# A change to a kernel

A Trainium2 kernel in Tile. Each change is traced through the code before it is run; then its result is given, and at the end why.

## The inputs

From the reference program:

~~~python
D_MODEL = 2048
BATCH = 1
SEQ = 256
DEPTH = 1
DEC_BATCH = 1
DEC_SEQ = 64
PAST_LEN = 128
CHUNK = 64
Q_BLOCK = 128
EPS = 1e-6
NEG = -1e30
N_BRANCH = 4
BRANCH_W = D_MODEL // 4
HEAD_D = 64
H_A = BRANCH_W // HEAD_D
H_B = BRANCH_W // HEAD_D
N_PREV_CHUNKS = 8
B_REACH = N_PREV_CHUNKS * CHUNK
REL_CLIP = 256
H_C = BRANCH_W // (2 * HEAD_D)
T5_BUCKETS = 32
T5_MAX_DIST = 512
H_D = BRANCH_W // HEAD_D
MLA_NOPE = 64
MLA_ROPE = 32
MLA_V = 64
Q_LORA = 3 * D_MODEL // 16
KV_LORA = D_MODEL // 16
ROPE_THETA = 10000.0
MLA_SCALE = (MLA_NOPE + MLA_ROPE) ** -0.5
IN_WIDTHS = (3 * BRANCH_W, 3 * BRANCH_W, 3 * BRANCH_W, Q_LORA + KV_LORA + MLA_ROPE,
             N_BRANCH * BRANCH_W, N_BRANCH * D_MODEL)
D_IN = sum(IN_WIDTHS)
SPLIT_POINTS = tuple(int(c) for c in np.cumsum(IN_WIDTHS)[:-1])
kernel_name = 'hybrid_streaming_encoder_step'
_first_inputs = setup_inputs
_narrow_inputs = setup_inputs
~~~

The reference program's inputs, by name, type and shape:

~~~text
x_prompt: float32 [1, 256, 2048]
x_sample: float32 [1, 64, 2048]
cache_sb_k: float32 [1, 1, 128, 8, 64]
cache_sb_v: float32 [1, 1, 128, 8, 64]
cache_band_k: float32 [1, 1, 128, 8, 64]
cache_band_v: float32 [1, 1, 128, 8, 64]
cache_diff_k: float32 [1, 1, 128, 4, 2, 64]
cache_diff_v: float32 [1, 1, 128, 4, 128]
cache_mla_ckv: float32 [1, 1, 128, 128]
cache_mla_krope: float32 [1, 1, 128, 32]
norm_pre: float32 [1, 2048]
norm_post: float32 [1, 2048]
w_in: float32 [1, 2048, 15392]
band_bias: float32 [1, 513, 8]
t5_table: float32 [32, 4]
diff_lambda: float32 [1, 4, 64]
diff_subln: float32 [1, 128]
mla_q_norm: float32 [1, 384]
mla_w_q_up: float32 [1, 384, 768]
mla_kv_norm: float32 [1, 128]
mla_w_kv_up: float32 [1, 128, 1024]
w_branch: float32 [1, 4, 512, 2048]
w_out: float32 [1, 2048, 2048]
~~~

## The kernel

This version passes the check below. Parts that the changes do not touch are left out, as marked.

~~~python
import math
from contextlib import ExitStack
import numpy as np
import concourse.bass as bass
import concourse.tile as tile
from concourse import mybir
from concourse._compat import with_exitstack
F32 = mybir.dt.float32
F32R = mybir.dt.float32r
AF = mybir.ActivationFunctionType
OP = mybir.AluOpType
AX = mybir.AxisListType
D = 2048
KC = D // 128
SP = 256
SS = 64
T = SP + SS
PAST = 128
EPS = 1e-6
NEG = -1e30
DIN = 15392
COL_A, COL_B, COL_C, COL_D, COL_G, COL_M = 0, 1536, 3072, 4608, 5152, 7200
MLA_SCALE = 96.0 ** -0.5
LAM_INIT = 0.8 - 0.6 * math.exp(-0.0)
NCP = 192
C_TRI, C_MD, C_MS, C_CS, C_OH = 0, 128, 384, 512, 832
NCE = 1216
def make_consts():
# ... lines 29 to 44 left out
    cq = np.concatenate([np.tile(cos, (8, 1)), np.tile(sin, (8, 1))], axis=1).astype(np.float32)
# ... lines 46 to 53 left out
def hybrid_streaming_kernel(ctx, tc, ins, outs):
    nc = tc.nc
    ctx.enter_context(tc.manual_schedule())
    PSUM = bass.MemoryType.PSUM
    def flat(ap, spec):
        return ap.rearrange(spec)
# ... lines 60 to 69 left out
    def rows(ap):
        names = "l b s" + "".join(" d%d" % i for i in range(len(ap.shape) - 3))
        tail = " ".join("d%d" % i for i in range(len(ap.shape) - 3))
        return ap.rearrange(f"{names} -> (l b s) ({tail})")
    O = {k: v if len(v.shape) == 2 else rows(v) for k, v in outs.items() if k not in ("xp", "xs")}
    CKT = {"A": ins["sb_k_t"], "B": ins["band_k_t"], "C": ins["diff_k_t"]}
    CV = {"A": rows(ins["cache_sb_v"]), "B": rows(ins["cache_band_v"]), "C": rows(ins["cache_diff_v"])}
    OUTK = {"A": "o_sb_k_t", "B": "o_band_k_t", "C": "o_diff_k_t"}
    OUTV = {"A": ("sb_v_p", "sb_v_s"), "B": ("band_v_p", "band_v_s"), "C": ("diff_v_p", "diff_v_s")}
    cpool = ctx.enter_context(tc.tile_pool(name="cpool", bufs=1))
    wpool = ctx.enter_context(tc.tile_pool(name="wpool", bufs=1))
    xpool = ctx.enter_context(tc.tile_pool(name="xpool", bufs=1))
    sgpool = ctx.enter_context(tc.tile_pool(name="sgpool", bufs=1))
    dpool = ctx.enter_context(tc.tile_pool(name="dpool", bufs=1, space=bass.MemoryType.DRAM))
    psm = ctx.enter_context(tc.tile_pool(name="psm", bufs=2, space=PSUM))
    psa = ctx.enter_context(tc.tile_pool(name="psa", bufs=4, space=PSUM))
    turn = [0]
    def new_pm():
        turn[0] ^= 1
        return psm.tile([128, 2, 512], F32, name="pm", tag=f"pm{turn[0]}", bufs=1)
    def spare_pm():
        return psm.tile([128, 2, 512], F32, name="sp", tag=f"pm{turn[0] ^ 1}", bufs=1)
    def att():
        return psa.tile([128, 512], F32, name="att", tag="att", bufs=4)
    ppool_ctx = ExitStack()
    ppool = ppool_ctx.enter_context(tc.tile_pool(name="ppool", bufs=1))
    xf = ppool.tile([128, KC, T + 1], F32, name="xf")
    xsq = ppool.tile([128, KC, T], F32, name="xsq")
    cp = cpool.tile([128, NCP], F32, name="cp")
    ident, sel = cp[:, 0:128], cp[:, 128:192]
    wkr = ppool.tile([128, KC, 32], F32, name="wkr")
    nrm = cpool.tile([128, 24], F32, name="nrm")
    npost = nrm[:, 0:16]
    def load_x(a, b, q=nc.sync, r=slice(0, 128)):
        q.dma_start(xf[r, a:b, :], ins["x_t"][r, a:b, :])
    eps = cpool.tile([128, 1], F32, name="eps")
    nc.gpsimd.memset(eps, EPS)
    warm = cpool.tile([128, 1], F32, name="warm")
    ones = cpool.tile([128, 128], F32, name="ones")
    nc.gpsimd.memset(ones, 1.0)
    spin = spare_pm()[:, 0]
    for _ in range(8):
        nc.tensor.matmul(spin[:, 0:128], ones, ones, start=True, stop=True)
    xhi = xpool.tile([128, KC, T], F32R, name="xhi", tag="xhi")
    xlo = xpool.tile([128, KC, T], F32R, name="xlo", tag="xlo")
    gate = xpool.tile([128, 4, 4, T], F32, name="gate", tag="gate")
    rstat = cpool.tile([128, 8], F32, name="rstat")
    rbc = cpool.tile([128, 2, T], F32, name="rbc")
    def rb(n, i=0, rows=slice(0, 128), cols=slice(0, T)):
        w = cols.stop - cols.start
        r = rbc[rows, i:i + 1, cols]
        return r[:, 0] if n == 1 else r.to_broadcast([rows.stop - rows.start, n, w])
    def scaled(out, ps, n, i=0, rows=slice(0, 128), cols=slice(0, T)):
        nc.vector.tensor_tensor(out, ps, rb(n, i, rows, cols), op=OP.mult)
    NRAW, NHL = 4, 4
    units = []
    def std_unit(src, kn, cols, mm, post=None):
        units.append(dict(src=src, kn=kn, cols=cols, mm=mm, post=post))
    def emit_load(u):
        load_part(nc.sync, u, 0, u["kn"])
    def load_part(q, u, k0, k1, c0=0, c1=None, r=slice(0, 128)):
        kn, c = u["kn"], u["cols"]
        if "raw" not in u:
            u["raw"] = wpool.tile([128, 1024], F32, name="raw", tag="raw", bufs=NRAW)
        raw = u["raw"][:, :kn * c].rearrange("p (k c) -> p k c", k=kn)
        src = u["src"].rearrange("(k p) c -> p k c", p=128)
        q.dma_start(raw[r, k0:k1, c0:c1], src[r, k0:k1, c0:c1])
    def hi_part(u, a, b):
        if "hi" not in u:
            u["hi"] = wpool.tile([128, 1024], F32R, name="whi", tag="whi", bufs=NHL)
            u["lo"] = wpool.tile([128, 1024], F32R, name="wlo", tag="wlo", bufs=NHL)
        nc.scalar.activation(u["hi"][:, a:b], u["raw"][:, a:b], AF.Copy)
    def lo_part(u, a, b):
        nc.vector.tensor_tensor(u["lo"][:, a:b], u["raw"][:, a:b], u["hi"][:, a:b].bitcast(F32), op=OP.subtract)
    def emit_split(u):
        n = u["kn"] * u["cols"]
        hi = wpool.tile([128, 1024], F32R, name="whi", tag="whi", bufs=NHL)
        raw = u["raw"][:, :n]
        lo = wpool.tile([128, 1024], F32R, name="wlo", tag="wlo", bufs=NHL)
        h, l = hi[:, :n], lo[:, :n]
        if u.get("perm"):
            raw = raw.rearrange("p (h t c) -> p t h c", t=2, c=64)
            h = h.rearrange("p (t h c) -> p t h c", t=2, c=64)
            l = l.rearrange("p (t h c) -> p t h c", t=2, c=64)
        nc.scalar.activation(h, raw, AF.Copy)
        nc.vector.tensor_tensor(l, raw, h.bitcast(F32), op=OP.subtract)
        u["hi"], u["lo"] = hi, lo
    def mm3(out, wh, wl, xh, xl, first, last):
        nc.tensor.matmul(out, wh, xh, start=first, stop=False)
        nc.tensor.matmul(out, wh, xl, start=False, stop=False)
        nc.tensor.matmul(out, wl, xh, start=False, stop=last)
    def group(wsrc, r0, c0, KN, xh, xl, post, x0=0, pers=4, cols=256):
        box = {}
        assert pers * cols == 1024
        def mk(j):
            def mm(u):
                if j == 0:
                    box["ps"] = new_pm()
                ps = box["ps"]
                h = u["hi"].rearrange("p (k c) -> p k c", c=cols)
                l = u["lo"].rearrange("p (k c) -> p k c", c=cols)
                for kk in range(pers):
                    k = j * pers + kk
                    for m in range(cols // 128):
                        mm3(ps[:, m, :T], h[:, kk, m * 128:(m + 1) * 128], l[:, kk, m * 128:(m + 1) * 128],
                            xh()[:, x0 + k, :], xl()[:, x0 + k, :], k == 0, k == KN - 1)
            return mm
        for j in range(KN // pers):
            last = j == KN // pers - 1
            std_unit(wsrc[r0 + j * pers * 128:r0 + (j + 1) * pers * 128, c0:c0 + cols], pers, cols, mk(j),
                     (lambda: post(box["ps"])) if last else None)
            units[-1]["left"] = KN // pers - 1 - j if j else 0
    XH, XL = (lambda: xhi), (lambda: xlo)
    def win(c0, post):
        group(w_in, 0, c0, KC, XH, XL, post)
    later = []
    slot = [0]
    def step(gens, active=None):
        for g in list(gens if active is None else gens[:active]):
            if g[1] > slot[0]:
                continue
            try:
                w = next(g[0])
                g[1] = slot[0] + (w or 1)
            except StopIteration:
                gens.remove(g)
    def spare_ok(most):
        return slot[0] >= len(units) or 0 < units[slot[0]].get("left", 0) <= most
    def pair(*gens):
        live = [dict(gen=g, due=0, bar=None) for g in gens]
# ... lines 200 to 221 left out
        def append(self, g):
            super().append([g, 0])
    light, heavy = Queue(), Queue()
    def defer(fn, n=2):
        later.append([slot[0] + n, fn])
    def run_background():
        for e in list(later):
            if e[0] <= slot[0]:
                later.remove(e)
                e[1]()
        step(light)
        if slot[0] >= M["last_q"]:
            step(heavy, 1)
    R = {}
    p1_ctx = ExitStack()
    def open_phase1():
        p1 = p1_ctx.enter_context(tc.tile_pool(name="p1", bufs=1))
        R["p1"] = p1
        ce = p1.tile([128, C_OH], F32, name="ce")
        nc.scalar.dma_start(ce, ins["ce"][:, 0:C_OH])
        oh = p1.tile([128, 384], F32, name="oh", tag="bp", bufs=2)
        nc.scalar.dma_start(oh, ins["ce"][:, C_OH:NCE])
        R["oh"] = oh
        R["ce"] = ce
        cq = p1.tile([128, 2, T], F32, name="cq", tag="vt", bufs=1)
        nc.scalar.dma_start(cq, ins["cq"].rearrange("p (o t) -> p o t", o=2))
        R["cq"] = cq
        R["trr"] = p1.tile([128, 256], F32R, name="trr")
        mdz = p1.tile([128, 256], F32, name="mdz")
        nc.gpsimd.memset(mdz, 0.0)
        nc.gpsimd.memset(mdz[0:64, 192:256], NEG)
        R["mdz"] = mdz
        sm = p1.tile([128, 64], F32, name="smallp")
        R["sm"] = sm
        nc.gpsimd.tensor_copy(sm[:, 0:5], nrm[:, 16:21])
        dl = ins["diff_lambda"].rearrange("l i d -> (l i d)")
        lv = p1.tile([128, 256], F32, name="lv", tag="lv")
        nc.scalar.dma_start(lv, bass.AP(tensor=dl.tensor, offset=dl.offset, ap=[[0, 128], [1, 256]]))
        R["lv"] = lv
        tab = p1.tile([128, 4], F32, name="tab")
        nc.gpsimd.memset(tab, 0.0)
        nc.scalar.dma_start(tab[0:32, :], ins["t5_table"])
        R["tab"] = tab
        scr = dpool.tile([128, 12, 384], F32, name="scr")
        R["scr"] = scr
        bb = ins["bb"]
        nc.scalar.dma_start(scr[:, 0:8, :], bass.AP(tensor=bb.tensor, offset=bb.offset,
                                                    ap=[[0, 128], [384, 8], [1, 384]]))
    def setup_small():
        yield 6
        sm, p1 = R["sm"], R["p1"]
        lv = R["lv"].rearrange("p (a b d) -> p a b d", a=2, b=2)
        pr = p1.tile([128, 2, 64], F32, name="lvp", tag="lvp")
        nc.vector.tensor_tensor(pr, lv[:, :, 0, :], lv[:, :, 1, :], op=OP.mult)
        nc.vector.tensor_reduce(sm[:, 8:10], pr, axis=AX.X, op=OP.add)
        nc.scalar.activation(sm[:, 10:12], sm[:, 8:10], AF.Exp)
        nc.vector.tensor_tensor(sm[:, 12:13], sm[:, 11:12], sm[:, 10:11], op=OP.subtract)
        nc.vector.tensor_scalar(sm[:, 13:14], sm[:, 12:13], -LAM_INIT, None, op0=OP.add)
        nc.vector.memset(sm[:, 14:15], 1.0)
        nc.vector.tensor_copy(sm[64:128, 14:15], sm[64:128, 13:14])
        nc.vector.tensor_scalar(sm[:, 15:16], sm[:, 4:5], 1.0 - LAM_INIT, None, op0=OP.mult)
        nc.scalar.activation(R["trr"][:, 0:128], R["ce"][:, C_TRI:C_TRI + 128], AF.Copy)
        nc.scalar.activation(R["trr"][:, 128:256], ones, AF.Copy)
        yield
        ps = att()
        nc.tensor.matmul(ps[0:4, :384], R["tab"], R["oh"], start=True, stop=True)
        t5 = p1.tile([4, 384], F32, name="t5", tag="t0", bufs=2)
        nc.vector.tensor_copy(t5, ps[0:4, :384])
        t5d = dpool.tile([4, 384], F32, name="t5d")
        nc.gpsimd.dma_start(t5d, t5)
        t = t5d[0]
        nc.gpsimd.dma_start(R["scr"][:, 8:12, :], bass.AP(tensor=t.tensor, offset=t.offset,
                                                          ap=[[0, 128], [384, 4], [1, 384]]))
    def toeplitz(dst, h, c0, n, r=128):
        s = R["scr"][0, h]
        nc.gpsimd.dma_start(dst, bass.AP(tensor=s.tensor, offset=s.offset + 127 + c0,
                                         ap=[[12 * 384 - 1, r], [1, n]]))
    def load_bias(heads):
        p1 = R["p1"]
        bp = p1.tile([128, 2, 256], F32, name="bp", tag="bp", bufs=2)
        bs = p1.tile([128, 192], F32, name="bs", tag="bs", bufs=2)
# ... lines 303 to 311 left out
    def copy_on(i, out, in_):
        if i % 2 == 0:
            nc.vector.tensor_copy(out, in_)
        else:
            nc.scalar.activation(out, in_, AF.Copy)
    def qblk(q, p):
        return q[:, p, 256:384]
    def softmax_front(S, SSp, bias, bsamp, scale, z, mx, st):
        for j in range(2):
            b = bias[j]
            nc.vector.tensor_tensor_reduce(z[:, j * 384:j * 384 + 128], S[j][:, 0:128], b[:, 128:256], scale, -3e38,
                                           OP.add, OP.max, mx[:, 2 * j:2 * j + 1])
            nc.vector.tensor_tensor_reduce(z[:, j * 384 + 128:j * 384 + 384], S[j][:, 128:384], b, scale, -3e38,
                                           OP.add, OP.max, mx[:, 2 * j + 1:2 * j + 2])
        SSp, zs = SSp
        nc.vector.tensor_tensor_reduce(zs, SSp, bsamp, scale, -3e38, OP.add, OP.max, mx[:, 4:5])
        nc.vector.tensor_scalar(mx[:, 5:10], mx[:, 0:5], -1.0, None, op0=OP.mult)
        for c, (a, b) in enumerate(BLK):
            nc.scalar.activation(z[:, a:b], z[:, a:b], AF.Exp, bias=mx[:, 5 + c:6 + c], accum_out=st[:, c:c + 1])
    BLK = ((0, 128), (128, 384), (384, 512), (512, 768), (768, 960))
    def pv64(z, v, vc, n, p):
        o = att()
        for blk, (a, b), first in ((0, (0, 256), True), (1, (128, 256), False), (2, (256, 320), True),
                                   (3, (256, 320), False)):
            for j in range(2):
                nc.tensor.matmul(o[64 * j:64 * j + 64, a:b], v[:, blk, vc + 64 * j:vc + 64 * j + 64], z[j][blk],
                                 start=first, stop=not first)
        put(n, p, o[:, :T])
    done = {}
    def put(n, m, o):
        if done.get(("g", n, m)):
            nc.vector.tensor_tensor(gate[:, n, m, :], o, gate[:, n, m, :], op=OP.mult)
        else:
            nc.scalar.activation(gate[:, n, m, :], o, AF.Copy)
        done[("o", n, m)] = True
    def gate_post(n, m0):
        def post(ps):
            s = R["p1"].tile([128, 2, T], F32, name="sg1", tag="vt", bufs=1)
# ... lines 350 to 367 left out
    def transposes_pt(z, p):
        p1 = R["p1"]
        zt = p1.tile([128, 1024], F32, name="zt", tag="t1", bufs=2)
# ... lines 371 to 374 left out
        else:
            tps = [att(), att()]
            ts = att()[:, 0:256].rearrange("p (a c) -> p a c", a=2)
        for j, tp in enumerate(tps):
            for b in range(3):
                nc.tensor.transpose(tp[:, b * 128:(b + 1) * 128], z[:, j * 384 + b * 128:j * 384 + (b + 1) * 128], ident)
        nc.tensor.transpose(ts[:, 0], z[:, 832:960], ident)
        nc.tensor.transpose(ts[:, 1], z[:, 768:896], ident)
        for j, tp in enumerate(tps):
            copy_on(j, zt[:, j * 384:(j + 1) * 384], tp[:, :384])
        copy_on(1, zt[:, 768:1024].rearrange("p (a c) -> p a c", a=2), ts)
        return zt
    def attn_softmax(kind, n, hf, p, q, k, v, bias_heads=None):
        p1 = R["p1"]
        if kind == "D":
            yield 2
        if bias_heads is not None:
            bp, bsamp = load_bias(bias_heads)
            bias = [bp[:, 0], bp[:, 1 if len(bias_heads) > 1 else 0]]
        else:
            bias = [R["mdz"]] * 2
            bsamp = R["mdz"][:, 0:192]
        z = p1.tile([128, 1024], F32, name="z", tag="t0", bufs=2)
        mx = p1.tile([128, 16], F32, name="mx", tag="mx", bufs=4)
        st = p1.tile([128, 16], F32, name="st", tag="st", bufs=4)
        yield 0, 1
        if p == 0:
            sp = spare_pm()
            S = [sp[:, 0], sp[:, 1]]
        else:
            S = [att(), att()]
        if kind == "D":
            for j in range(2):
                qh = q[:, 2 * p + j, :]
                nc.tensor.matmul(S[j][:, 0:128], qh[:, 0:128], k[:, j, 0:128], start=True, stop=True)
                nc.tensor.matmul(S[j][:, 128:384], qh[:, 128:256], k[:, j, 0:256], start=True, stop=True)
            scale = MLA_SCALE
        else:
            for a, n_k in ((0, 128), (128, 256)):
                for j in range(2):
                    r = slice(64 * j, 64 * j + 64)
                    nc.tensor.matmul(S[j][:, a:a + n_k], q[r, p, a:a + 128], k[r, p, 0:n_k], start=True, stop=True)
            scale = 1.0
        yield 0, 0
# ... lines 419 to 455 left out
        zt = p1.tile([128, 1024], F32, name="zt", tag="t1", bufs=2)
# ... lines 457 to 471 left out
        oc = p1.tile([128, 2, T], F32, name="oc", tag="t2", bufs=2)
# ... lines 473 to 479 left out
    def rnorm(r, sq, n):
        ps = att()
        nc.tensor.matmul(ps[:, :T], ones, sq, start=True, stop=True)
        nc.scalar.activation(r, ps[:, :T], AF.Sqrt, bias=eps, scale=1.0 / n)
        nc.vector.reciprocal(r, r)
    def rnorm_front(sq, n):
        ps = att()
        rs = R["p1"].tile([128, 8], F32, name="rs", tag="rs", bufs=4)
        for t, a in enumerate((0, 128, 192)):
            nc.tensor.matmul(ps[:, 2 * t:2 * t + 2], sq[:, a:a + 128], ones[:, 0:2], start=True, stop=True)
        nc.scalar.activation(rs[:, 0:6], ps[:, 0:6], AF.Sqrt, bias=eps, scale=1.0 / n)
        nc.vector.reciprocal(rs[:, 0:6], rs[:, 0:6])
        return rs
    def rnorm_back(rs):
        ps = att()
        for t, a in enumerate((0, 128, 192)):
            nc.tensor.transpose(ps[:, a:a + 128], rs[:, 2 * t:2 * t + 1].to_broadcast([128, 128]), ident)
        return ps[:, :T]
    def attn_stick(n, hf, p, q, k, v):
        p1 = R["p1"]
        t0 = p1.tile([128, 1024], F32, name="a0", tag="t0", bufs=2)
        t1 = p1.tile([128, 1024], F32, name="a1", tag="t1", bufs=2)
        t2 = p1.tile([128, 1024], F32, name="a2", tag="t2", bufs=2)
        yield 0, 1
        if p == 0:
            sp = spare_pm()
            S = [sp[:, 0], sp[:, 1], sp[:, :, 384:512]]
        else:
            S = [att(), att(), None]
        for kb, a, b in ((0, 0, 256), (128, 256, 384)):
            for j in range(2):
                r = slice(64 * j, 64 * j + 64)
                nc.tensor.matmul(S[j][:, a:b], k[r, p, kb:kb + 128], q[r, p, kb:256], start=True, stop=True)
        yield 0, 0
        if p:
            S[2] = att()[:, 0:256].rearrange("p (a c) -> p a c", a=2)
        nc.tensor.matmul(S[2][:, 0], k[:, p, 256:384], qblk(q, p), start=True, stop=True)
        nc.tensor.matmul(S[2][:, 1], k[:, p, 320:448], qblk(q, p), start=True, stop=True)
        def into(t):
            pr = t[:, 0:768].rearrange("p (b j c) -> p j b c", b=3, j=2)
            return [(pr[:, j], S[j][:, 0:384].rearrange("p (b c) -> p b c", b=3)) for j in range(2)] + [
                (t[:, 768:1024].rearrange("p (a c) -> p a c", a=2), S[2])]
        for (o2, s), (o1, _) in zip(into(t2), into(t1)):
            nc.scalar.activation(o2, s, AF.Relu)
            nc.scalar.activation(o1, s, AF.Relu, scale=-1.0)
        yield 1
        nc.vector.tensor_tensor(t0, t1, t2, op=OP.add)
        nc.scalar.preload_act_table_set("natural_log_exp_and_others")
        nc.scalar.activation(t0, t0, AF.Exp, scale=-1.0)
        nc.scalar.activation(t0, t0, AF.Ln, bias=1.0)
        yield 3
        nc.vector.tensor_tensor(t2, t2, t0, op=OP.add)
        nc.vector.tensor_tensor(t1, t1, t0, op=OP.add)
        def mask(t):
            md = R["ce"][:, C_MD:C_MD + 384]
            for a, b in ((0, 256), (512, 896)):
                nc.vector.tensor_tensor(t[:, a:b], t[:, a:b], md[:, 0:b - a], op=OP.mult)
        mask(t2)
        yield 1
        while M.get("split"):
            yield 1
        M["split"] = True
        parts = ((0, 512), (512, 1024))
        hl = [[sgpool.tile([128, b - a], F32R, name=nm, tag="sg", bufs=4) for a, b in parts] for nm in ("lh", "ll")]
        for h, (a, b) in zip(hl[0], parts):
            nc.scalar.activation(h, t2[:, a:b], AF.Copy)
        yield 1
        for h, l, (a, b) in zip(*hl, parts):
            nc.vector.tensor_tensor(l, t2[:, a:b], h.bitcast(F32), op=OP.subtract)
        yield 2
        L = [att(), att()]
        tri, one = R["trr"][:, 0:128], R["trr"][:, 128:256]
        for g in range(2):
            for i, h in enumerate(hl):
                nc.tensor.matmul(L[g], tri, h[g], start=i == 0, stop=False)
        for i, h in enumerate(hl):
            nc.tensor.matmul(L[0][:, 256:512], one, h[1][:, 0:256], start=False, stop=i == 1)
            nc.tensor.matmul(L[1][:, 384:512], one, h[1][:, 256:384], start=False, stop=i == 1)
        M["split"] = False
        for s, (a, b) in zip(L, parts):
            nc.vector.tensor_tensor(t1[:, a:b], t1[:, a:b], s, op=OP.add)
        nc.scalar.activation(t1, t1, AF.Exp, scale=-1.0)
        yield 3
        mask(t1)
        yield 2, 0
        both = t1[:, 0:512].rearrange("p (b j c) -> p j b c", b=2, j=2)
        pv64([(both[:, j], t1[:, 512 + 128 * j:640 + 128 * j], t1[:, 896 + 64 * j:960 + 64 * j],
               t1[:, 768 + 64 * j:832 + 64 * j]) for j in range(2)], v, p * 128, n, 2 * hf + p)
    def half_branch(kind, n, hf, col):
        H = {}
        def post_q(ps):
            p1 = R["p1"]
            q = p1.tile([128, 2, 384], F32, name="q", tag="q", bufs=3)
            scaled(q[:, :, 0:256], ps[:, :, 0:256], 2, 1, cols=slice(0, 256))
            for j in range(2):
                mine, other = slice(64 * j, 64 * j + 64), slice(64 - 64 * j, 128 - 64 * j)
                to = slice(256 + 64 * j, 320 + 64 * j)
                nc.gpsimd.memset(q[other, :, to], 0.0)
                scaled(q[mine, :, to], ps[mine, :, 256:320], 2, 1, mine, slice(256, 320))
            H["q"] = q
        def post_k(ps):
            p1 = R["p1"]
            k = p1.tile([128, 2, 448], F32, name="k", tag="k", bufs=5)
            H["k"] = k
            scaled(k[:, :, 0:320], ps[:, :, :T], 2)
            f = slice(hf * 256, hf * 256 + 256)
            nc.gpsimd.dma_start(k[:, :, 320:448], CKT[kind][f, :].rearrange("(a p) t -> p a t", p=128))
            defer(lambda: nc.sync.dma_start(O[OUTK[kind]][f, :].rearrange("(a p) t -> p a t", p=128), k[:, :, 0:320]))
        def post_v(ps):
            p1 = R["p1"]
            vt = p1.tile([128, 2, T], F32, name="vt", tag="vt", bufs=1)
            nc.scalar.activation(vt, ps[:, :, :T], AF.Copy)
            v = p1.tile([128, 4, 256], F32, name="v", tag="v", bufs=3)
            H["v"] = v
            nc.gpsimd.memset(v[64:128, 3, :], 0.0)
            nc.gpsimd.dma_start(v[:, 2, :], CV[kind][:, hf * 256:hf * 256 + 256])
            light.append(v_prep(vt))
        def v_prep(vt):
            v = H["v"]
            yield 2
            tp = att()
            for b in range(2):
                for p in range(2):
                    nc.tensor.transpose(tp[:, b * 256 + p * 128:b * 256 + p * 128 + 128], vt[:, p, b * 128:(b + 1) * 128],
                                        ident)
            ts = att()
            for p in range(2):
                nc.tensor.transpose(ts[0:64, p * 128:(p + 1) * 128], vt[:, p, 256:320], ident)
            for b in range(2):
                nc.scalar.activation(v[:, b, :], tp[:, b * 256:(b + 1) * 256], AF.Copy, scale=rstat[:, 2 * b:2 * b + 1])
            nc.scalar.activation(v[0:64, 3, :], ts[0:64, 0:256], AF.Copy, scale=rstat[0:64, 4:5])
            c0 = hf * 256
            def store():
                nc.sync.dma_start(O[OUTV[kind][0]][:, c0:c0 + 256].rearrange("(t p) c -> p t c", p=128), v[:, 0:2, :])
                r0 = 64 if kind == "B" else 0
                nc.sync.dma_start(O[OUTV[kind][1]][r0:r0 + 64, c0:c0 + 256], v[0:64, 3, :])
            defer(store)
            if kind == "A":
                gens = [attn_stick(n, hf, p, H["q"], H["k"], v) for p in range(2)]
            else:
                heads = [[4 * hf + 2 * p, 4 * hf + 2 * p + 1] if kind == "B" else [8 + 2 * hf + p] for p in range(2)]
                gens = [attn_softmax(kind, n, hf, p, H["q"], H["k"], v, heads[p]) for p in range(2)]
            heavy.append(pair(*gens))
        return [lambda: win(col + hf * 256, post_q), lambda: win(col + 512 + hf * 256, post_k),
                lambda: win(col + 1024 + hf * 256, post_v)]
    M = {}
    def post_d1(ps):
        p1 = R["p1"]
        M["qd"] = p1.tile([128, 3, T], F32, name="qd", tag="t0", bufs=2)
        M["kvd"] = p1.tile([128, 3, T], F32, name="kvd", tag="t1", bufs=2)
        scaled(M["kvd"][:, 0, :], ps[1][:, :T], 1)
        scaled(M["qd"][:, 2, :], ps[0][:, :T], 1)
        nc.scalar.activation(M["kvd"][:, 1, :], M["kvd"][:, 0, :], AF.Square)
        M["pc"] = p1.tile([128, 128], F32, name="pc", tag="pc")
        nc.gpsimd.dma_start(M["pc"], ins["ckv_t"])
        M["kr"] = sgpool.tile([96, 448], F32, name="kr", tag="sg", bufs=4)
        nc.gpsimd.dma_start(M["kr"][64:96, T:448], ins["krope_t"])
        light.append(kv_norm())
    def kv_norm():
        p1 = R["p1"]
# ... lines 640 to 645 left out
        M["ch"] = sgpool.tile([128, 448], F32R, name="ch", tag="sg", bufs=4)
        M["cl"] = sgpool.tile([128, 448], F32R, name="cl", tag="sg", bufs=4)
# ... lines 648 to 652 left out
    def post_d0(ps):
        p1 = R["p1"]
        qd = M["qd"]
        scaled(qd[:, 0:2, :], ps[:, :, :T], 2)
        sq = p1.tile([128, 3, T], F32, name="sq", tag="t2", bufs=2)
        nc.scalar.activation(sq, qd, AF.Square)
        for k in (1, 2):
            nc.gpsimd.tensor_tensor(sq[:, 0, :], sq[:, 0, :], sq[:, k, :], op=OP.add)
        M["sq"] = sq
        light.append(q_norm())
    def q_norm():
        p1 = R["p1"]
# ... lines 665 to 669 left out
        M["qh"] = p1.tile([128, 3, T], F32R, name="qh", tag="t1", bufs=2)
        M["ql"] = p1.tile([128, 3, T], F32R, name="ql", tag="t2", bufs=2)
# ... lines 672 to 676 left out
    def krope_mm():
        M["krp"] = att()
        for k in range(KC):
            c = slice(32 * (k % 4), 32 * (k % 4) + 32)
            nc.tensor.matmul(M["krp"][c, :T], wkr[:, k, :], xf[:, k, :T], start=k < 4, stop=k >= KC - 4)
    def krope():
        p1, ce, kr = R["p1"], R["ce"], M["kr"]
        ka = p1.tile([128, 2, T], F32, name="ka", tag="t0", bufs=2)
# ... lines 685 to 692 left out
        kz = p1.tile([128, 2, 448], F32, name="kz", tag="t2", bufs=2)
# ... lines 694 to 700 left out
    def kv_unit(hf):
        def mm(u):
            p1 = R["p1"]
            h, l = u["hi"], u["lo"]
            ch, cl = M["ch"], M["cl"]
            ps = new_pm()
            for i in range(2):
                a = i * 128
                mm3(ps[:, i, :448], h[:, a:a + 128], l[:, a:a + 128], ch, cl, True, True)
            v = p1.tile([128, 4, 256], F32, name="v", tag="v", bufs=3)
            M["v", hf] = v
            nc.gpsimd.memset(v[64:128, 3, :], 0.0)
            pv = [att(), att()]
            TT = ((0, 128, 0), (128, 128, 1), (320, 128, 2), (256, 64, 3))
            for t, (a, n, blk) in enumerate(TT):
                mm3(pv[t // 2][:n, (t % 2) * 256:(t % 2) * 256 + 256], ch[:, a:a + n], cl[:, a:a + n], h[:, 256:512],
                    l[:, 256:512], True, True)
            nc.scalar.activation(v[:, 0:2, :], pv[0].rearrange("p (a c) -> p a c", a=2), AF.Copy)
            for i in range(2):
                k = p1.tile([128, 2, 448], F32, name="kd", tag="k", bufs=5)
                M["k", 2 * hf + i] = k
                nc.vector.tensor_copy(k[0:64, 0, :], ps[0:64, i, :448])
                nc.scalar.activation(k[0:64, 1, :], ps[64:128, i, :448], AF.Copy)
            nc.vector.tensor_copy(v[:, 2, :], pv[1][:, 0:256])
            nc.vector.tensor_copy(v[0:64, 3, :], pv[1][0:64, 256:512])
            for i in range(2):
                nc.vector.tensor_copy(M["k", 2 * hf + i][64:128], M["kz"][64:128])
        units.append(dict(src=w_kvup[:, hf * 512:(hf + 1) * 512], kn=1, cols=512, mm=mm, post=None, perm=True))
    def q_unit(u0):
        box = {}
        def mm(u):
            h = u["hi"][:, :768].rearrange("p (k c) -> p k c", c=256)
            l = u["lo"][:, :768].rearrange("p (k c) -> p k c", c=256)
            ps = new_pm()
            box["ps"] = ps
            for j in range(2):
                for k in range(3):
                    mm3(ps[:, j, :T], h[:, k, j * 128:(j + 1) * 128], l[:, k, j * 128:(j + 1) * 128],
                        M["qh"][:, k, :], M["ql"][:, k, :], k == 0, k == 2)
        def post_rope():
            p1, ps = R["p1"], box["ps"]
            cos, sin = R["cq"][:, 0, :], R["cq"][:, 1, :]
            x1, x2 = ps[:, 0, :T], ps[:, 1, :T]
            t = p1.tile([128, 3, T], F32, name="rq", tag="t0", bufs=2)
            nc.vector.tensor_tensor(t[:, 0, :], x1, cos, op=OP.mult)
            nc.vector.tensor_tensor(t[:, 2, :], x2, sin, op=OP.mult)
            nc.vector.tensor_tensor(t[:, 0, :], t[:, 0, :], t[:, 2, :], op=OP.subtract)
            nc.vector.tensor_tensor(t[:, 1, :], x2, cos, op=OP.mult)
            nc.vector.tensor_tensor(t[:, 2, :], x1, sin, op=OP.mult)
            nc.vector.tensor_tensor(t[:, 1, :], t[:, 1, :], t[:, 2, :], op=OP.add)
            for g in range(2):
                q = p1.tile([128, 4, T], F32, name="qm", tag="q", bufs=3)
                M["q", g] = q
                for i in range(2):
                    m = 32 * (2 * g + i)
                    for o in range(2):
                        nc.gpsimd.tensor_copy(q[64 + 32 * o:96 + 32 * o, 2 * i:2 * i + 2, :],
                                              t[m:m + 32, o:o + 1, :].to_broadcast([32, 2, T]))
        def post_nope():
            ps, g = box["ps"], u0 - 1
            q = M["q", g]
            for j in range(2):
                nc.scalar.activation(q[0:64, j:4:2, :], ps[64 * j:64 * j + 64, :, :T], AF.Copy)
            heavy.append(pair(*(attn_softmax("D", 3, g, p % 2, q, M["k", p], M["v", g])
                                for p in (2 * g, 2 * g + 1))))
        units.append(dict(src=w_qup[:, u0 * 256:(u0 + 1) * 256], kn=3, cols=256, mm=mm,
                          post=post_nope if u0 else post_rope))
    def d_units():
        box = []
        def mk(j):
            def mm(u):
# ... lines 772 to 775 left out
                for kk in range(2):
# ... lines 777 to 784 left out
                    for i, m in todo:
                        w, x = wx[i]
                        nc.tensor.matmul((box[0][:, m] if m < 2 else box[1][m - 2])[:, :T], w[:, kk, m * 128:(m + 1) * 128], x[:, k, :],
                                         start=k == 0 and i == 0, stop=k == KC - 1 and i == 2)
                if j == 7:
                    krope_mm()
            return mm
        def post():
            post_d1(box[1])
            post_d0(box[0])
            light.append(krope())
        for j in range(8):
            std_unit(w_in[j * 256:(j + 1) * 256, COL_D:COL_D + 512], 2, 512, mk(j), post if j == 7 else None)
    d_units()
    def gates(n, m):
        win(COL_G + n * 512 + m * 256, gate_post(n, 2 * m))
    aq, ak, av = half_branch("A", 0, 0, COL_A)
    aq()
    ak()
    kv_unit(0)
    kv_unit(1)
    q_unit(0)
    av()
    q_unit(1)
    gates(3, 0)
    q_unit(2)
    M["last_q"] = len(units)
    for n, m in ((3, 1), (0, 0), (0, 1)):
        gates(n, m)
    for f in (half_branch("A", 0, 1, COL_A) + half_branch("B", 1, 0, COL_B) + half_branch("B", 1, 1, COL_B) +
              half_branch("C", 2, 0, COL_C)):
        f()
    gates(1, 0)
    for f in half_branch("C", 2, 1, COL_C):
        f()
    gates(1, 1)
    for m in range(2):
        gates(2, m)
    n_phase1 = len(units)
    P2 = {}
    p2_ctx = ExitStack()
    SG = {}
    def merge_post(n):
        def post(ps):
            s = sgpool.tile([128, 2, T], F32, name="sg", tag="sg", bufs=4)
            scaled(s, ps[:, :, :T], 2)
            nc.scalar.activation(s, s, AF.Sigmoid)
            SG[n] = s
        return post
    def open_phase2():
        while light or heavy or later:
            slot[0] += 1
            run_background()
        p1_ctx.close()
        pool = p2_ctx.enter_context(tc.tile_pool(name="p2", bufs=1))
        P2["ghi"] = pool.tile([128, 16, T], F32R, name="ghi")
        P2["glo"] = pool.tile([128, 16, T], F32R, name="glo")
        P2["yhi"] = pool.tile([128, 16, T], F32R, name="yhi")
        P2["ylo"] = pool.tile([128, 16, T], F32R, name="ylo")
        P2["pool"] = pool
    def split_gated(n):
        def fn():
            g = gate[:, n]
            h, l = P2["ghi"][:, 4 * n:4 * n + 4, :], P2["glo"][:, 4 * n:4 * n + 4, :]
            for m in range(4):
                nc.scalar.activation(h[:, m], g[:, m], AF.Copy)
                nc.vector.tensor_tensor(l[:, m], g[:, m], h[:, m].bitcast(F32), op=OP.subtract)
        return fn
    def branch_post(i, n, dp):
        def post(ps):
            if "scr" not in P2:
                P2["scr"] = xpool.tile([128, 4936], F32, name="scr2", tag="gate")
                P2["n"] = 0
            scr = P2["scr"]
            def part(c):
                return scr[:, 2048 + c * 640:2688 + c * 640].rearrange("p (a t) -> p a t", a=2)
# ... lines 861 to 874 left out
    GH, GL = (lambda: P2["ghi"]), (lambda: P2["glo"])
# ... lines 876 to 878 left out
        def branch(i, n):
            group(w_br, n * 512, dp * 256, 4, GH, GL, branch_post(i, n, dp), x0=4 * n)
# ... lines 881 to 892 left out
    E = {}
    def open_phase3():
        ytp = xpool.tile([128, 2, D], F32, name="ytp", tag="xhi")
        xrp = xpool.tile([128, 2, D], F32, name="xrp", tag="xlo")
# ... lines 897 to 905 left out
        npb = P2["pool"].tile([128, 256], F32, name="npb")
# ... lines 907 to 911 left out
    def out_post(e, n):
        def post(ps):
            sq = P2["scr"][:, 2048 + (e // 2 % 2) * 640:2688 + (e // 2 % 2) * 640].rearrange("p (a t) -> p a t", a=2)
            yg = sgpool.tile([128, 2, T], F32, name="yg", tag="sg", bufs=4)
            nc.scalar.activation(sq, ps[:, 0:n, :T], AF.Square)
            for i in range(n):
                nc.scalar.activation(yg[:, i, :], ps[:, i, :T], AF.Copy, scale=npost[:, e + i:e + i + 1])
            if e == 0:
                nc.vector.tensor_tensor(E["acc"], sq[:, 0, :], sq[:, 1, :], op=OP.add)
            else:
                for i in range(n):
                    nc.vector.tensor_tensor(E["acc"], E["acc"], sq[:, i, :], op=OP.add)
            if e == 12:
                nc.scalar.activation(E["fin"][:, 6:7], eps, AF.Sqrt)
                light.append(stat_acc())
            def tr():
                for t in range(2):
                    tp = att()
                    for i in range(n):
                        nc.tensor.transpose(tp[:, i * 128:(i + 1) * 128], yg[:, i, t * 128:(t + 1) * 128], ident)
                    nc.scalar.activation(E["y"][:, t, e * 128:(e + n) * 128], tp[:, 0:n * 128], AF.Copy)
                tp = att()
                for i in range(n):
                    nc.tensor.transpose(tp[0:64, i * 128:(i + 1) * 128], yg[:, i, 256:320], ident)
                r, c = (0, e) if e < 8 else (64, e - 8)
                nc.scalar.activation(E["ys"][r:r + 64, c * 128:(c + n) * 128], tp[0:64, 0:n * 128], AF.Copy)
            def gen():
                yield
                tr()
            light.append(gen())
        return post
    def stat_acc():
        yield 2
        ps = att()
        for t in range(2):
            nc.tensor.matmul(ps[:, 2 * t:2 * t + 2], E["acc"][:, t * 128:(t + 1) * 128], ones[:, 0:2],
                             start=True, stop=True)
        for h in range(2):
            nc.tensor.matmul(ps[64 * h:64 * h + 64, 4:6], E["acc"][:, 256:320], ones[:, 0:2], start=True, stop=True)
        nc.vector.tensor_scalar(E["fin"][:, 0:6], ps[:, 0:6], 1.0 / D, EPS, op0=OP.mult, op1=OP.add)
    def last_group(c0):
        us = []
        def tile_mm(t, j, ps):
            h, l = (us[j][k].rearrange("p (k c) -> p k c", c=256) for k in ("hi", "lo"))
            for kk in range(4):
                k = 4 * j + kk
                yh, yl = (P2["y" + n][:, k, 128 * t:128 * t + 128] if t < 2 else P2["g" + n][:, k, 0:128]
                          for n in ("hi", "lo"))
                nc.tensor.matmul(ps, yh, h[:, kk, :], start=k == 0, stop=False)
                nc.tensor.matmul(ps, yh, l[:, kk, :], start=False, stop=False)
                nc.tensor.matmul(ps, yl, h[:, kk, :], start=False, stop=k == KC - 1)
        def finish(t, ps):
            r, s = rstat[:, t:t + 1], rstat[:, 4 + t:5 + t]
            nc.scalar.activation(P2["scr"][:, 2048:2304], ps, AF.Square, accum_out=s)
            nc.scalar.activation(r, s, AF.Sqrt, bias=E["fin"][:, 2 * t:2 * t + 1], scale=1.0 / D)
            y, x = (E["y"][:, t], E["x"][:, t]) if t < 2 else (E["ys"], E["xs"])
            w = 0 if t < 2 else 64
            nc.vector.tensor_tensor(y[w:128, y.shape[1] - 256:], ps[w:128], E["npb"][w:128], op=OP.mult)
            nc.vector.reciprocal(r, r)
            for a in range(0, y.shape[1], 512):
                z = y[:, a:a + 512]
                nc.vector.scalar_tensor_tensor(z, z, r, x[:, a:a + 512], op0=OP.mult, op1=OP.add)
                if t < 2:
                    nc.sync.dma_start(o_xp[t * 128:(t + 1) * 128, a:a + 512], z)
                else:
                    for h, q in ((0, nc.sync), (1, nc.scalar)):
                        q.dma_start(o_xs[:, h * 1024 + a:h * 1024 + a + 512], z[64 * h:64 * h + 64])
        def new_ps():
            return new_pm()[:, 0, 0:256]
        def mk(j):
            def mm(u):
                us.append(u)
                if j == 0:
                    E["ps"] = new_ps()
                tile_mm(0, j, E["ps"])
            return mm
        def post():
            finish(0, E["ps"])
            for t in (1, 2):
                ps = new_ps()
                for j in range(4):
                    tile_mm(t, j, ps)
                finish(t, ps)
        for j in range(4):
            std_unit(w_out[j * 512:(j + 1) * 512, c0:c0 + 256], 4, 256, mk(j), post if j == 3 else None)
    YH, YL = (lambda: P2["yhi"]), (lambda: P2["ylo"])
    pre[len(units)] = [open_phase3]
    for g in range(7):
        group(w_out, 0, g * 256, KC, YH, YL, out_post(2 * g, 2))
    last_group(D - 256)
    FIRST = 8
    for q, r in ((nc.sync, slice(0, 64)), (nc.scalar, slice(64, 128))):
        load_x(0, 1, q, r)
        load_part(q, units[0], 0, 1, 0, 256, r)
    load_part(nc.sync, units[0], 0, 1, 256, 512)
    nc.scalar.activation(warm, eps, AF.Copy)
    def first_load(i):
        for k in (1,) if i == 0 else (0, 1) if i < 3 else ():
            load_x(2 * i + k, 2 * i + k + 1)
            load_part(nc.sync, units[i], k, k + 1)
        if i >= 3:
            load_x(2 * i, 2 * i + 2)
            emit_load(units[i])
    for i in range(NRAW):
        first_load(i)
    TN = ((0, 128), (1, 128), (2, 64))
    def x_hi(k):
        nc.scalar.activation(xhi[:, k, :], xf[:, k, :T], AF.Copy, scale=xf[:, k, T:T + 1])
    def x_lo(k):
        nc.vector.scalar_tensor_tensor(xlo[:, k, :], xf[:, k, :T], xf[:, k, T:T + 1], xhi[:, k, :].bitcast(F32),
                                       op0=OP.mult, op1=OP.subtract)
    def x_square(c):
        nc.scalar.activation(xsq[:, 4 * c:4 * c + 4, :], xf[:, 4 * c:4 * c + 4, :T], AF.Square)
    def x_sum(a, n, c):
        nc.vector.tensor_tensor(xsq[:, a:a + n, :], xsq[:, a:a + n, :], xsq[:, c:c + n, :], op=OP.add)
    def kr_scale():
        nc.vector.tensor_tensor(wkr, wkr, xf[:, :, T:T + 1].to_broadcast([128, KC, 32]), op=OP.mult)
    def x_rms():
        acc = xsq[:, 0, :]
        ps = M["rms"] = att()
        for t, n in TN:
            nc.tensor.matmul(ps[:n, 2 * t:2 * t + 2], acc[:, t * 128:t * 128 + n], ones[:, 0:2], start=True, stop=True)
        nc.scalar.activation(rstat[:, 0:4], ps[:, 0:4], AF.Sqrt, bias=eps, scale=1.0 / D)
        nc.scalar.activation(rstat[0:64, 4:6], ps[0:64, 4:6], AF.Sqrt, bias=eps[0:64], scale=1.0 / D)
        nc.vector.reciprocal(rstat[:, 0:4], rstat[:, 0:4])
        nc.vector.reciprocal(rstat[0:64, 4:6], rstat[0:64, 4:6])
    def x_rbc():
        tp = M["rms"][:, 64:64 + T]
        for t, n in TN:
            nc.tensor.transpose(tp[:, t * 128:t * 128 + n], rstat[:n, 2 * t:2 * t + 1].to_broadcast([n, 128]), ident[:n, :n])
        nc.scalar.activation(rbc[:, 0, :], tp, AF.Copy)
        nc.vector.tensor_scalar(rbc[:, 1, :], tp, 0.125, None, op0=OP.mult)
        ppool_ctx.close()
        open_phase1()
        light.append(setup_small())
        nc.gpsimd.dma_start(O["o_band_k_past"], rows(ins["cache_band_k"])[64:128, :])
        nc.gpsimd.dma_start(O["band_v_s"][0:64, :], CV["B"][64:128, :])
    early = {1: [lambda: x_square(0)],
             3: [lambda: x_square(1), lambda: x_sum(0, 4, 4)],
             4: [lambda: x_square(2), lambda: x_sum(0, 4, 8)],
             5: [lambda: x_square(3), lambda: x_sum(0, 4, 12)],
             6: [lambda: x_sum(0, 2, 2), lambda: x_sum(0, 1, 1), kr_scale]}
    late = {8: x_rbc}
    late_post = {7: 8}
    AHEAD = NHL - 1
    def first_split(i):
        u = units[i]
        for k in range(2):
            cuts = ((0, 256), (256, 512)) if i + k == 0 else ((0, 512),)
            x_hi(2 * i + k)
            for a, b in cuts:
                hi_part(u, 512 * k + a, 512 * k + b)
            x_lo(2 * i + k)
            for a, b in cuts:
                lo_part(u, 512 * k + a, 512 * k + b)
    for i in range(AHEAD):
        first_split(i)
        first_load(NRAW + i)
    for i, u in enumerate(units):
        slot[0] = i
        if FIRST <= i + NRAW - 1 < len(units):
            emit_load(units[i + NRAW - 1])
        for fn in pre.get(i, ()):
            fn()
        for fn in early.get(i, ()):
            fn()
        if i + AHEAD < FIRST:
# ... lines 1079 to 1090 left out
        for j, at in late_post.items():
# ... lines 1092 to 1096 left out
_INS = ["x_prompt", "x_sample", "cache_sb_v", "cache_band_k", "cache_band_v", "cache_diff_v",
        "w_in", "t5_table",
        "diff_lambda", "norm_post", "mla_w_kv_up", "w_branch", "w_out"]
_OUTS = [("xp", (1, SP, D)), ("xs", (1, SS, D)),
# ... lines 1101 to 1104 left out
def kernel(**inputs):
# ... lines 1106 to 1111 left out
    x_t = np.concatenate([np.concatenate([x_p, x_s]), np.asarray(inputs["norm_pre"])]).T
# ... lines 1113 to 1125 left out
    feed, ins, outs = {}, {}, {}
    for n, a in arrays.items():
        feed[f"in_{n}"] = a
        ins[n] = nc.dram_tensor(f"in_{n}", a.shape, mybir.dt.from_np(a.dtype), kind="ExternalInput").ap()
    for n, s in _OUTS:
        outs[n] = nc.dram_tensor(f"out_{n}", s, F32, kind="ExternalOutput").ap()
# ... lines 1132 to 1135 left out
    def token_major(a, shape):
        a = np.ascontiguousarray(a.T)
        return a[:SP].reshape(1, 1, SP, *shape), a[SP:].reshape(1, 1, SS, *shape)
# ... lines 1139 to 1147 left out
~~~

## The check

Each version is built for the chip and then run in the instruction-level simulator with its race detector on. The run must end, and the outputs must be finite and agree with the reference within bounds. A version can fail by a data race, a semaphore race, a deadlock, NaN or inf, wrong values, a read of memory that it has not written, or a refusal by the build. The simulator fills memory that was never written with NaN and refuses most reads of bytes that still belong to an earlier tile. Tile gives a tile its slot at its first write; tiles of one tag take their slots in the order in which the code first writes them, while other ready work may be reordered; a deadlock over slots is found when the kernel is built.

## Change 1, to the kernel above

~~~diff
--- before.py
+++ after.py
@@ -100,8 +100,8 @@
     wkr = ppool.tile([128, KC, 32], F32, name="wkr")
     nrm = cpool.tile([128, 24], F32, name="nrm")
     npost = nrm[:, 0:16]
-    def load_x(a, b, q=nc.sync, r=slice(0, 128)):
-        q.dma_start(xf[r, a:b, :], ins["x_t"][r, a:b, :])
+    def load_x(a, b):
+        nc.sync.dma_start(xf[:, a:b, :], ins["x_t"][:, a:b, :])
     eps = cpool.tile([128, 1], F32, name="eps")
     nc.gpsimd.memset(eps, EPS)
     warm = cpool.tile([128, 1], F32, name="warm")
@@ -127,13 +127,13 @@
         units.append(dict(src=src, kn=kn, cols=cols, mm=mm, post=post))
     def emit_load(u):
         load_part(nc.sync, u, 0, u["kn"])
-    def load_part(q, u, k0, k1, c0=0, c1=None, r=slice(0, 128)):
+    def load_part(q, u, k0, k1, c0=0, c1=None):
         kn, c = u["kn"], u["cols"]
         if "raw" not in u:
             u["raw"] = wpool.tile([128, 1024], F32, name="raw", tag="raw", bufs=NRAW)
         raw = u["raw"][:, :kn * c].rearrange("p (k c) -> p k c", k=kn)
         src = u["src"].rearrange("(k p) c -> p k c", p=128)
-        q.dma_start(raw[r, k0:k1, c0:c1], src[r, k0:k1, c0:c1])
+        q.dma_start(raw[:, k0:k1, c0:c1], src[:, k0:k1, c0:c1])
     def hi_part(u, a, b):
         if "hi" not in u:
             u["hi"] = wpool.tile([128, 1024], F32R, name="whi", tag="whi", bufs=NHL)
@@ -243,7 +243,7 @@
         nc.scalar.dma_start(oh, ins["ce"][:, C_OH:NCE])
         R["oh"] = oh
         R["ce"] = ce
-        cq = p1.tile([128, 2, T], F32, name="cq", tag="vt", bufs=1)
+        cq = p1.tile([128, 2, T], F32, name="cq", tag="q", bufs=3)
         nc.scalar.dma_start(cq, ins["cq"].rearrange("p (o t) -> p o t", o=2))
         R["cq"] = cq
         R["trr"] = p1.tile([128, 256], F32R, name="trr")
@@ -397,7 +397,7 @@
         z = p1.tile([128, 1024], F32, name="z", tag="t0", bufs=2)
         mx = p1.tile([128, 16], F32, name="mx", tag="mx", bufs=4)
         st = p1.tile([128, 16], F32, name="st", tag="st", bufs=4)
-        yield 0, 1
+        yield 0, 1 if kind == "C" else 2
         if p == 0:
             sp = spare_pm()
             S = [sp[:, 0], sp[:, 1]]
@@ -500,7 +500,7 @@
         t0 = p1.tile([128, 1024], F32, name="a0", tag="t0", bufs=2)
         t1 = p1.tile([128, 1024], F32, name="a1", tag="t1", bufs=2)
         t2 = p1.tile([128, 1024], F32, name="a2", tag="t2", bufs=2)
-        yield 0, 1
+        yield 0, 2
         if p == 0:
             sp = spare_pm()
             S = [sp[:, 0], sp[:, 1], sp[:, :, 384:512]]
@@ -536,17 +536,15 @@
                 nc.vector.tensor_tensor(t[:, a:b], t[:, a:b], md[:, 0:b - a], op=OP.mult)
         mask(t2)
         yield 1
-        while M.get("split"):
-            yield 1
-        M["split"] = True
-        parts = ((0, 512), (512, 1024))
-        hl = [[sgpool.tile([128, b - a], F32R, name=nm, tag="sg", bufs=4) for a, b in parts] for nm in ("lh", "ll")]
-        for h, (a, b) in zip(hl[0], parts):
-            nc.scalar.activation(h, t2[:, a:b], AF.Copy)
+        lh = p1.tile([128, 1024], F32R, name="lh", tag="t0", bufs=2)
+        nc.scalar.activation(lh, t2, AF.Copy)
         yield 1
-        for h, l, (a, b) in zip(*hl, parts):
-            nc.vector.tensor_tensor(l, t2[:, a:b], h.bitcast(F32), op=OP.subtract)
-        yield 2
+        ll = [sgpool.tile([128, 512], F32R, name="ll", tag="sg", bufs=4) for _ in range(2)]
+        for g in range(2):
+            a = slice(512 * g, 512 * g + 512)
+            nc.vector.tensor_tensor(ll[g], t2[:, a], lh[:, a].bitcast(F32), op=OP.subtract)
+        hl = [[lh[:, 0:512], lh[:, 512:1024]], ll]
+        yield 2, 0
         L = [att(), att()]
         tri, one = R["trr"][:, 0:128], R["trr"][:, 128:256]
         for g in range(2):
@@ -555,9 +553,9 @@
         for i, h in enumerate(hl):
             nc.tensor.matmul(L[0][:, 256:512], one, h[1][:, 0:256], start=False, stop=i == 1)
             nc.tensor.matmul(L[1][:, 384:512], one, h[1][:, 256:384], start=False, stop=i == 1)
-        M["split"] = False
-        for s, (a, b) in zip(L, parts):
-            nc.vector.tensor_tensor(t1[:, a:b], t1[:, a:b], s, op=OP.add)
+        for g, s in enumerate(L):
+            a = t1[:, 512 * g:512 * g + 512]
+            nc.vector.tensor_tensor(a, a, s, op=OP.add)
         nc.scalar.activation(t1, t1, AF.Exp, scale=-1.0)
         yield 3
         mask(t1)
@@ -802,14 +800,15 @@
     aq()
     ak()
     kv_unit(0)
+    av()
     kv_unit(1)
+    gates(3, 0)
     q_unit(0)
-    av()
+    gates(3, 1)
     q_unit(1)
-    gates(3, 0)
     q_unit(2)
     M["last_q"] = len(units)
-    for n, m in ((3, 1), (0, 0), (0, 1)):
+    for n, m in ((0, 0), (0, 1)):
         gates(n, m)
     for f in (half_branch("A", 0, 1, COL_A) + half_branch("B", 1, 0, COL_B) + half_branch("B", 1, 1, COL_B) +
               half_branch("C", 2, 0, COL_C)):
@@ -1000,10 +999,9 @@
         group(w_out, 0, g * 256, KC, YH, YL, out_post(2 * g, 2))
     last_group(D - 256)
     FIRST = 8
-    for q, r in ((nc.sync, slice(0, 64)), (nc.scalar, slice(64, 128))):
-        load_x(0, 1, q, r)
-        load_part(q, units[0], 0, 1, 0, 256, r)
-    load_part(nc.sync, units[0], 0, 1, 256, 512)
+    load_part(nc.scalar, units[0], 0, 1, 0, 256)
+    load_x(0, 1)
+    load_part(nc.scalar, units[0], 0, 1, 256, 512)
     nc.scalar.activation(warm, eps, AF.Copy)
     def first_load(i):
         for k in (1,) if i == 0 else (0, 1) if i < 3 else ():
@@ -1022,10 +1020,13 @@
                                        op0=OP.mult, op1=OP.subtract)
     def x_square(c):
         nc.scalar.activation(xsq[:, 4 * c:4 * c + 4, :], xf[:, 4 * c:4 * c + 4, :T], AF.Square)
-    def x_sum(a, n, c):
-        nc.vector.tensor_tensor(xsq[:, a:a + n, :], xsq[:, a:a + n, :], xsq[:, c:c + n, :], op=OP.add)
+    def x_square_pool(c):
+        x = xf[:, 4 * c:4 * c + 4, :T]
+        nc.gpsimd.tensor_tensor(xsq[:, 4 * c:4 * c + 4, :], x, x, op=OP.mult)
+    def x_sum(a, n, c, on=nc.vector):
+        on.tensor_tensor(xsq[:, a:a + n, :], xsq[:, a:a + n, :], xsq[:, c:c + n, :], op=OP.add)
     def kr_scale():
-        nc.vector.tensor_tensor(wkr, wkr, xf[:, :, T:T + 1].to_broadcast([128, KC, 32]), op=OP.mult)
+        nc.gpsimd.tensor_tensor(wkr, wkr, xf[:, :, T:T + 1].to_broadcast([128, KC, 32]), op=OP.mult)
     def x_rms():
         acc = xsq[:, 0, :]
         ps = M["rms"] = att()
@@ -1046,11 +1047,12 @@
         light.append(setup_small())
         nc.gpsimd.dma_start(O["o_band_k_past"], rows(ins["cache_band_k"])[64:128, :])
         nc.gpsimd.dma_start(O["band_v_s"][0:64, :], CV["B"][64:128, :])
-    early = {1: [lambda: x_square(0)],
-             3: [lambda: x_square(1), lambda: x_sum(0, 4, 4)],
-             4: [lambda: x_square(2), lambda: x_sum(0, 4, 8)],
-             5: [lambda: x_square(3), lambda: x_sum(0, 4, 12)],
-             6: [lambda: x_sum(0, 2, 2), lambda: x_sum(0, 1, 1), kr_scale]}
+    early = {0: [lambda: x_square_pool(0)],
+             1: [lambda: x_square(1)] + [lambda n=n: x_sum(0, n, n, nc.gpsimd) for n in (4, 2, 1)],
+             3: [lambda: x_square(2)],
+             5: [lambda: x_square(3), lambda: x_sum(8, 4, 12)],
+             6: [lambda: x_sum(8, 2, 10), lambda: x_sum(8, 1, 9), lambda: x_sum(0, 1, 8)]}
+    early[4] = [kr_scale]
     late = {8: x_rbc}
     late_post = {7: 8}
     AHEAD = NHL - 1
~~~

### Trace

1. The hunks, in order.
   - `load_x` and `load_part` lose the row split and `load_x` its queue argument.
   - `cq` moves from tag "vt" (one slot) to tag "q" (three slots).
   - `attn_softmax` yields `0, 1 if kind == "C" else 2`, and `attn_stick` yields `0, 2`, before taking `spare_pm`.
   - The `M["split"]` lock goes. `lh` becomes one F32R tile in tag "t0", `ll` stays as two tiles in "sg", and `yield 2` becomes `yield 2, 0`.
   - `av()` and `gates(3, ·)` move earlier among the kv and q units.
   - The opening loads go whole to the scalar and sync queues.
   - `x_square_pool`, `x_sum` on gpsimd, `kr_scale` on gpsimd, and a new `early` table.

2. Opening loads. `load_part(nc.scalar, units[0], 0, 1, 0, 256)` and the 256:512 call fill k=0 of unit 0, and `load_x(0, 1)` fills xf chunk 0. `first_load(0)` still takes k=1 for both tensors. Callers left: `first_load` uses `load_x(a, b)` and `load_part(nc.sync, u, k, k + 1)`, and `emit_load` passes four arguments. No remaining call names `r` or passes a queue to `load_x`. All bytes keep a writer.

3. The square sums. Early 0 writes xsq 0:4 from xf 0:4, loaded by `load_x(0, 1)`, `first_load(0)` and `first_load(1)` before the loop. Early 1 squares 4:8 (loads 2 and 3), then gpsimd adds 0:4+=4:8, 0:2+=2:4, 0:1+=1:2. xsq[0] holds chunks 0 to 7.
   Early 3 squares 8:12 (loads 4 and 5, issued in the `range(AHEAD)` loop). Early 5 squares 12:16 and adds 8:4+=12. Early 6 does 8:2+=10, 8:1+=9, then 0+=8. All sixteen chunks are counted once, and the sum ends at early 6, the same index as before. Does the loop lambda bind late? `lambda n=n:` binds 4, 2, 1.
   Operands are fp32 in SBUF, with no PSUM, so GpSimd may run them. The Trainium skill's GPSIMD page warns that consecutive Pool instructions are not a barrier between Q7 cores. Each add here reads, in a partition, only what the same core wrote in that partition, and the tile dependencies are tracked besides.

4. `kr_scale` at early 4, formerly 6. It reads all of wkr and `xf[:, :, T:T + 1]` for all 16 chunks. Who writes xf 14:16? `first_load(7)`. Loads 4 to 6 follow `first_split(0..2)`; the seventh lies in the left-out lines 1079 to 1090 under `if i + AHEAD < FIRST:`. `first_split(7)` falls at i=4 by that condition, and raw has four slots, so load 7 can follow the split of unit 3 at i=0. The load of wkr is not printed either. No printed line places either load after early 4. The consumer, `krope_mm`, runs at j == 7, after both placements. This stays as a residual risk, not a finding.

5. `cq` in tag "q". Size: cq is 2·320·4 = 2560 bytes, below the tag's largest, `qm` at 4·320·4 = 5120. The first writes run cq, A's q, qm0, qm1. qm1 is the fourth and needs cq's slot. cq's readers in `post_rope` are the four products with cos and sin, all emitted before the `for g in range(2)` copies; `krope` (partly left out) feeds kz, which `kv_unit` needs before `q_unit(0)`. So the release precedes the need in code order, and DVE does not wait for Pool there.

6. `vt` with one slot. A's `vt` is now written before `q_unit(0)`, possible because cq has left the tag. `v_prep` reads it after `yield 2`. The next writer is the `gates(3, 0)` post, after `kv_unit(1)` and four gate units, so about five slots later. The transposes are emitted before that. Tag "v" has kv0, A's v, kv1: three of three. Tag "k" has A's k and four kd: five of five.

7. Do the later tiles of "q" and "v" still find released slots? Let slot 0 be `last_q`. Groups now are gates(0,0) 0–3, gates(0,1) 4–7, A1 q 8–11, k 12–15, v 16–19, B q 20–23: four slots earlier than before, as gates(3,1) left this stretch.
   A0's pair opens at 0. With bar 2, `spare_ok` holds at j=1 (left 2), so S comes near slot 1; before, only j=2 had left 1. Then, with relu at about 1, the waits 1, 3, 1, 1, 2, 3, 2 give exp/ln at 2, sum at 5, `lh` at 6, `ll` at 7, L at 9, mask at 12, and pv64 at 14, with slack for the barrier inside `pair`, partly left out.
   A1's q at 11 needs A0's S matmuls, emitted near 1. A1's v at 19 needs pv64 near 14. B's q at 23 needs qm0 released by D0's S: start near 15, `yield 2` gives 17, and left 2 or 1 falls at 17 or 18, at worst 21. That margin is small, and it is bought by dropping the lock and widening the bar. No count shows an overrun.

8. The spare bank. At j=1 the other pm buffer is the previous group's. Is its post still to come? `post` hangs on the last unit of that group, emitted before j=1, and Tile orders the new tile after the release. The readers (relu, or `softmax_front`) come a step later, before the next `new_pm` at j=0. One slot earlier leaves more room, not less. Kind "C" keeps 1. The conditional parses as `(0, (1 if … else 2))`.

9. The split tiles. `lh` takes "t0", 4096 bytes as a0. In a pair the writes are a0(p0), a0(p1), lh(p0), lh(p1). a0(p0) is last read by `t1, t1, t0` before mask, which precedes lh(p0) in the same generator; likewise p1. If p1 lags, lh(p0) takes the free slot and a0(p1) the released one. No cycle.
   "sg": two `ll` each for two generators make four of four, so the lock's purpose is gone; kr, ch and cl were last used by krope and the kv units. `merge_post` is phase 2.

10. PSUM. Without the lock both L pairs may be live: 2+2 = 4 att banks. The other mix, p1's two S banks with p0's L, also makes four; L's reader `tensor_tensor(a, a, s)` is emitted in the same step as its last matmul, so p1's `S[2]` can follow. Both F32R operands hold: `hl[0]` slices lh 0:512 and 512:1024, the same columns as before, and the start flags are unaltered.

11. Gate order. `put` multiplies if `("g", n, m)` is set, else copies; gates(3, ·) now come before D's output, and `done` handles either order as far as printed.

12. Weighing. No step gave a certain fault. The riskiest new access is `kr_scale` at early 4 reading wkr and xf 14:16, which the printed lines do not contradict; the next is the "q" slot for B's q, closed by D0's S at about 17 to 21 against 23. The forecast is that the build succeeds and the outputs agree; if it fails, a slot deadlock is the likeliest form.

Verdict before the run: it passes the check (chance of passing: 77 in 100).

### Result

The version passed the check. It also gave the right result on a Trainium2 chip.

## Why change 1 passed

A near version deadlocked:

~~~text
DeadlockException: Deadlock detected!
Tile vt_998 (needed by I-999, InstActivation from kernel.py::585) is waiting for a slot of tag 'vt' (without tag= or offset=, a tile's tag is its name) of pool 'p1' (bufs=1); all of that tag's slots are held by cq_490.
Tile raw_1145 (needed by I-1146, InstDMACopy from kernel.py::136) is waiting for a slot of tag 'raw' (without tag= or offset=, a tile's tag is its name) of pool 'wpool' (bufs=4); all of that tag's slots are held by raw_1003, raw_1043, raw_1074, raw_1115.
Tile pm_1049 (needed by I-1050, InstMatmult from kernel.py::158) is waiting for a slot of tag 'pm1' of pool 'psm' (bufs=1); all of that tag's slots are held by pm_883.
[cut]
~~~

From that version to this one:

~~~diff
--- before.py
+++ after.py
@@ -244,5 +244,5 @@
         R["oh"] = oh
         R["ce"] = ce
-        cq = p1.tile([128, 2, T], F32, name="cq", tag="vt", bufs=1)
+        cq = p1.tile([128, 2, T], F32, name="cq", tag="q", bufs=3)
         nc.scalar.dma_start(cq, ins["cq"].rearrange("p (o t) -> p o t", o=2))
         R["cq"] = cq
@@ -537,8 +537,12 @@
         mask(t2)
         yield 1
-        hl = [t.bitcast(F32R) for t in (t0, t2)]
-        nc.scalar.activation(hl[0], t2, AF.Copy)
+        lh = p1.tile([128, 1024], F32R, name="lh", tag="t0", bufs=2)
+        nc.scalar.activation(lh, t2, AF.Copy)
         yield 1
-        nc.vector.tensor_tensor(hl[1], t2, t0, op=OP.subtract)
+        ll = [sgpool.tile([128, 512], F32R, name="ll", tag="sg", bufs=4) for _ in range(2)]
+        for g in range(2):
+            a = slice(512 * g, 512 * g + 512)
+            nc.vector.tensor_tensor(ll[g], t2[:, a], lh[:, a].bitcast(F32), op=OP.subtract)
+        hl = [[lh[:, 0:512], lh[:, 512:1024]], ll]
         yield 2, 0
         L = [att(), att()]
@@ -546,8 +550,8 @@
         for g in range(2):
             for i, h in enumerate(hl):
-                nc.tensor.matmul(L[g], tri, h[:, 512 * g:512 * g + 512], start=i == 0, stop=False)
+                nc.tensor.matmul(L[g], tri, h[g], start=i == 0, stop=False)
         for i, h in enumerate(hl):
-            nc.tensor.matmul(L[0][:, 256:512], one, h[:, 512:768], start=False, stop=i == 1)
-            nc.tensor.matmul(L[1][:, 384:512], one, h[:, 768:896], start=False, stop=i == 1)
+            nc.tensor.matmul(L[0][:, 256:512], one, h[1][:, 0:256], start=False, stop=i == 1)
+            nc.tensor.matmul(L[1][:, 384:512], one, h[1][:, 256:384], start=False, stop=i == 1)
         for g, s in enumerate(L):
             a = t1[:, 512 * g:512 * g + 512]
~~~

The change moves `av()` ahead of `q_unit(0)`, so `post_v` writes `vt` with `nc.scalar.activation(vt, ps[:, :, :T], AF.Copy)` before `post_rope` reads `cos, sin = R["cq"][:, 0, :], R["cq"][:, 1, :]`. With `cq` still in tag "vt", `bufs=1`, `vt` needs the slot before `cq`'s later readers have run. Those readers wait behind units that need `vt`'s progress.

The near version's message names this: `vt_998` waits and "all of that tag's slots are held by cq_490". The waits of `raw_1145` and `pm_1049` follow; `pm_883` is likely the PSUM tile that the blocked copy reads.

The line that prevents it is `cq = p1.tile([128, 2, T], F32, name="cq", tag="q", bufs=3)`. In "q" the first writes run `cq`, A's `q`, then two `qm` tiles. Only the second `qm` needs `cq`'s slot, and `post_rope`'s four products with cos and sin come before its loop over `qm`. The other lines that differ give the two parts tiles of their own, `lh` in tag "t0" and `ll` in "sg", with the matmul slices to match, and do not touch "vt".

The kernel before the change held `cq` in "vt" too; there `q_unit(0)` preceded `av()`.

The deciding rule comes from the section on the check and from the message: a tile takes its slot at its first write, in code order, and a one-slot tag serves the next tile only after release. The passing version also ran right on the chip; the near version gave no program.

The trace in hindsight. One sentence of step 3 is too wide: the first gpsimd add also reads xsq 4:8, which `x_square(1)` writes through `nc.scalar.activation`, not what the same core wrote; the tracked tile dependency covers that read. Step 6 decided it: `vt` can be written before `q_unit(0)` "because cq has left the tag". Step 5 counted the new tag: four first writes for three slots, with the fourth, the second `qm`, after the products.

Step 12 named `kr_scale` and B's `q` as the greater risks; the near version's run points at the `vt` slot instead. The pass settles, for the simulator, step 4's doubt over `wkr` and xf 14:16, and step 7's slot for B's `q`.

Step 4 rested on the left-out loop body, steps 7 and 8 on the left-out `pair`, and parts of steps 5 and 9 on `krope`. The slot numbers of step 7 remain an estimate that no printed output confirms.

To carry over. When units are reordered, check every one-slot tag they write: the tile already in the slot must have no reader left that waits behind the new first write, and a tile moved to another tag must be counted there in first-write order.
